# A change to a kernel

A Trainium2 kernel in Tile. Each change is traced through the code before it is run; then its result is given, and at the end why.

## The inputs

From the reference program:

~~~python
D_MODEL = 1024
BATCH = 1
SEQ = 512
DEPTH = 2
DEC_BATCH = 8
DEC_SEQ = 1
PAST_LEN = 4096
PAGE_SIZE = 128
D_INNER = D_MODEL
N_HEADS = 4
HEAD_DIM = D_INNER // N_HEADS
MCONV_W = 4
CCONV_W = 31
CHUNK = 64
N_SPLITS = 7
EPS = 1e-6
kernel_name = "hybrid_mlstm_conformer_conv_decode_step"
_first_inputs = setup_inputs
~~~

The reference program's inputs, by name, type and shape:

~~~text
x_prompt: float32 [1, 512, 1024]
x_sample: float32 [8, 1, 1024]
c_prompt: float32 [1, 1024]
c_sample: float32 [8, 1024]
state_mlstm_C: float32 [2, 8, 4, 256, 256]
state_mlstm_n: float32 [2, 8, 4, 256]
state_mlstm_m: float32 [2, 8, 4]
state_mlstm_conv: float32 [2, 8, 3, 1024]
state_conv: float32 [2, 8, 30, 1024]
w_ada: float32 [2, 1024, 3072]
b_ada: float32 [2, 3072]
norm_w: float32 [2, 1024]
w_in: float32 [2, 1024, 7168]
mconv_w: float32 [2, 4, 1024]
mconv_b: float32 [2, 1024]
w_q: float32 [2, 4, 256, 256]
w_k: float32 [2, 4, 256, 256]
w_v: float32 [2, 4, 256, 256]
w_gate: float32 [2, 3072, 8]
b_gate: float32 [2, 8]
gn_w: float32 [2, 1024]
skip: float32 [2, 1024]
w_br_m: float32 [2, 1024, 1024]
cconv_w: float32 [2, 31, 1024]
cconv_b: float32 [2, 1024]
cln_w: float32 [2, 1024]
cln_b: float32 [2, 1024]
w_br_c: float32 [2, 1024, 1024]
w_out: float32 [2, 1024, 1024]
final_norm_w: float32 [1024]
~~~

## The kernel

This version passes the check below. Parts that the changes do not touch are left out, as marked.

~~~python
from contextlib import ExitStack
import numpy as np
import concourse.bacc as bacc
import concourse.bass as bass
import concourse.tile as tile
from concourse import mybir
from concourse.bass_utils import run_bass_kernel_spmd
from concourse.masks import make_identity
F32 = mybir.dt.float32
F32R = mybir.dt.float32r
I32 = mybir.dt.int32
AF = mybir.ActivationFunctionType
ALU = mybir.AluOpType
AX = mybir.AxisListType
PSUM = bass.MemoryType.PSUM
DRAM = bass.MemoryType.DRAM
L = 2
D = 1024
KT = D // 128
TP = 512
TS = 8
T = TP + TS
HT = T // 2
QT = T // 4
H = 4
DH = 256
# ... lines 27 to 29 left out
S0 = 24
EPS = 1e-6
NEG = -1e30
NPAIR = 40
RAWB = 2
S8B = 3
WB = 3
T5B = 4
LOW = 1000
O_BADA = 0
O_NORM = 24
O_WG = 0
O_MCB = O_WG + 192
O_GN = O_MCB + 8
O_SKIP = O_GN + 8
O_CCB = O_SKIP + 8
O_CLW = O_CCB + 8
O_CLB = O_CLW + 8
O_MCW = O_CLB + 8
O_CCW = O_MCW + KT * W4
NV = O_CCW + KT * W31
PR_GAB = 0
PR_XM = 8
PR_ZM = 12
PR_GMB = 16
PR_ZC = 24
PR_GC = 28
PR_BRC = 32
PR_OUT = 36
def build(nc, tc, ctx, ap):
    def pool(name, bufs=1, **kw):
        return ctx.enter_context(tc.tile_pool(name=name, bufs=bufs, **kw))
    const = pool("const")
    big = pool("big")
    wts = pool("wts")
    s8 = pool("s8")
    tmp = pool("tmp")
    sml = pool("sml")
    psp = pool("psp", space=PSUM)
    dr = pool("dr", space=DRAM)
    v, s, g, te = nc.vector, nc.scalar, nc.gpsimd, nc.tensor
    ident = const.tile([128, 128], F32, name="ident")
    make_identity(nc, ident)
    sel32 = const.tile([128, 32], F32, name="sel32")
    selt = tmp.tile([128, 32], F32, tag="t520", bufs=T5B, name="selt")
    v.tensor_tensor(out=sel32, in0=ident[:, 0:32], in1=ident[:, 32:64], op=ALU.add)
    v.tensor_tensor(out=selt, in0=ident[:, 64:96], in1=ident[:, 96:128], op=ALU.add)
    v.tensor_tensor(out=sel32, in0=sel32, in1=selt, op=ALU.add)
    unused = const.tile([128, 1], F32, name="unused")
    v.tensor_reduce(out=unused, in_=sel32[:, 0:S0], op=ALU.add, axis=AX.X)
    ones = const.tile([128, 128], F32, name="ones")
    v.memset(ones, 1.0)
    selg = const.tile([128, 48], F32, name="selg")
    v.memset(selg, 0.0)
    v.tensor_copy(selg[:, 0:16].rearrange("p (i h) -> p i h", i=4),
                  sel32[:, 0:4].unsqueeze(1).to_broadcast([128, 4, 4]))
    v.tensor_copy(selg[:, 32:48].rearrange("p (i h) -> p i h", i=4),
                  sel32[:, 4:8].unsqueeze(1).to_broadcast([128, 4, 4]))
    selr = const.tile([48, 16], F32R, name="selr")
    v.memset(selr.bitcast(F32), 0.0)
    s.copy(selr[0:16], ident[0:16, 0:16])
    s.copy(selr[32:48], ident[0:16, 0:16])
    identr = const.tile([128, 128], F32R, name="identr")
    s.copy(identr, ident)
    mneg0 = tmp.tile([128, 128], F32, tag="t520", bufs=T5B, name="mneg0")
    g.memset(mneg0, 0.0)
    g.affine_select(out=mneg0, in_=mneg0, pattern=[[1, 128]], compare_op=ALU.is_ge,
                    fill=NEG, base=0, channel_multiplier=-1)
    mneg = const.tile([128, 128], F32R, name="mneg")
    s.copy(mneg, mneg0)
    mk = const.tile([16, TP], F32, name="mk")
    g.memset(mk, 1.0)
    mkv = mk.rearrange("p (b c) -> p b c", b=4)
    g.affine_select(out=mkv, in_=mkv, pattern=[[4, 4], [0, 128]], compare_op=ALU.is_gt,
                    fill=0.0, base=4, channel_multiplier=-1)
    fnw = const.tile([128, KT], F32, name="fnw")
    nc.sync.dma_start(fnw, ap["fnw"])
    zq = const.tile([128, KT * TS * TS + 32], F32, name="zq")
    v.memset(zq, 0.0)
    ur = const.tile([48, TP], F32R, name="ur")
    v.memset(ur.bitcast(F32), 0.0)
    vtok = const.tile([128, V1], F32, name="vtok")
    v.memset(vtok, 1.0)
    def pm(name):
        return psp.tile([128, 512], F32, tag="m", bufs=3, name=name)
    HALF = (slice(0, HT), slice(HT, T))
    def t520(name):
        return tmp.tile([128, T], F32, tag="t520", bufs=T5B, name=name)
    def rsqrt(vv, shape, tag):
        yi = sml.tile(shape, I32, tag="yi" + tag, bufs=1, name="yi")
        t = sml.tile(shape, F32, tag="yt" + tag, bufs=1, name="yt")
        y = yi.bitcast(F32)
        v.tensor_scalar(out=yi, in0=vv.bitcast(I32), scalar1=-0.5, scalar2=1597463007.0,
                        op0=ALU.mult, op1=ALU.add)
        for _ in range(3):
            v.tensor_tensor(out=t, in0=y, in1=y, op=ALU.mult)
            v.scalar_tensor_tensor(out=t, in0=t, scalar=-0.5, in1=vv, op0=ALU.mult, op1=ALU.mult)
            v.scalar_tensor_tensor(out=y, in0=t, scalar=1.5, in1=y, op0=ALU.add, op1=ALU.mult)
        return y
    def split_w(src, n, w=1024):
        out = []
        for i in range(n):
            sl = wts.tile([128, w], F32, tag="raw", bufs=RAWB, name="raw")
            nc.sync.dma_start(sl, src[:, i * w:(i + 1) * w])
            hi = wts.tile([128, w], F32R, tag="whi", bufs=WB, name="whi")
            lo = wts.tile([128, w], F32R, tag="wlo", bufs=WB, name="wlo")
            s.copy(hi, sl)
            g.tensor_tensor(out=lo, in0=sl, in1=hi.bitcast(F32), op=ALU.subtract)
            out.append((hi, lo))
        return out
    def dense(w, xh, xl, nk, evac):
        hi, lo = w
        for c in range(2):
            p = psp.tile([128, 512], F32, tag="d", bufs=3, name="pd")
            n = 0
            for k in range(nk):
                ws = slice(k * 128, (k + 1) * 128)
                for a, b in ((hi, xh), (hi, xl), (lo, xh)):
                    mm = te.matmul(p[:, 0:HT], a[:, ws], b[:, k, HALF[c]], start=(n == 0), stop=(n == 3 * nk - 1))
                    n += 1
            evac(HALF[c], p[:, 0:HT])
        return mm
    def col_sums(acc, src, first, last):
        for j in range(4):
            te.matmul(acc[32 * j:32 * j + 32, 0:QT], ones[:, 0:32], src[:, j * QT:(j + 1) * QT],
                      start=first, stop=last)
    def col_bcast(src, name):
        ps = []
        for c in range(2):
            p = pm(name)
            for j in range(2):
                te.matmul(p[:, j * QT:(j + 1) * QT],
                          ident[:, 64 * c + 32 * j:64 * c + 32 * j + 1].to_broadcast([128, 128]), src,
                          start=True, stop=True)
            ps.append(p[:, 0:HT])
        return ps
    def sum_sq(x):
        acc = pm("rms")
        for k in range(KT):
            sq = t520("sq")
            s.activation(sq, x[:, k, :], AF.Square)
            col_sums(acc, sq, k == 0, k == KT - 1)
        return acc
    def rstd_of(acc):
        var = sml.tile([128, QT], F32, tag="var", bufs=1, name="var")
        v.tensor_scalar(out=var, in0=acc[:, 0:QT], scalar1=1.0 / D, scalar2=EPS, op0=ALU.mult, op1=ALU.add)
        return rsqrt(var, [128, QT], "q")
    cT = const.tile([128, KT, 32], F32, name="cT")
    v.memset(cT, 0.0)
    cin = tmp.tile([128, KT, 9], F32, tag="t520", bufs=T5B, name="cin")
    nc.sync.dma_start(cin, ap["cT"])
    s.activation(cT[:, :, 0:9], cin, AF.Silu)
    def ada_chunk(l, c, tag):
        raw = big.tile([128, 4, 2, 512], F32, tag=tag, name="wada")
        for kp in range(0, 4, 2):
            nc.sync.dma_start(raw[:, kp:kp + 2], ap["w_ada"][l, c, kp:kp + 2].rearrange("a p k c -> p a k c"))
        acc = pm("ada")
        for k in range(KT):
            r = 32 * (k % 4)
            te.matmul(acc[r:r + 32, :], cT[:, k, :], raw[:, k // 2, k % 2, :], start=(k < 4), stop=(k >= 4))
        asb = t520("asb")
        s.copy(asb[:, 0:512], acc)
        return asb
    def ada_tail(mod, vec, c, asb):
        pt = pm("adat")
        for i in range(4):
            te.matmul(pt[:, i * 9:i * 9 + 9], asb[:, i * 128:(i + 1) * 128], sel32[:, 0:9], start=True, stop=True)
        v.tensor_tensor(out=mod[:, c * 4:c * 4 + 4, :], in0=pt[:, 0:36].rearrange("p (m r) -> p m r", r=9),
                        in1=vec[:, O_BADA + c * 4:O_BADA + c * 4 + 4].unsqueeze(2).to_broadcast([128, 4, 9]),
                        op=ALU.add)
    def ada_start(l):
        avec = sml.tile([128, 32], F32, tag="avec", bufs=2, name="avec")
        nc.sync.dma_start(avec, ap["avec"][l])
        mod = sml.tile([128, 24, 9], F32, tag="mod", bufs=2, name="mod")
        sa = sml.tile([128, KT, 9], F32, tag="sa", bufs=2, name="sa")
        return avec, mod, sa
    def ada_scale(l, vec, mod, sa, i):
        order = ((2, "q"), (3, "v"), (0, "k"), (1, "u"))
        if i < 4:
            pend.append((order[i][0], ada_chunk(l, *order[i])))
        if len(pend) == 2 or i == 4:
            ada_tail(mod, vec, *pend.pop(0))
        if i == 2:
            v.scalar_tensor_tensor(out=sa, in0=mod[:, 8:16, :], scalar=1.0,
                                   in1=vec[:, O_NORM:O_NORM + 8].unsqueeze(2).to_broadcast([128, KT, 9]),
                                   op0=ALU.add, op1=ALU.mult)
    def pcol(vec, o, k):
        return vec[:, o + k:o + k + 1]
    def split_act(hi, lo, src, eng=None):
        s.copy(hi, src)
        (eng or v).tensor_tensor(out=lo, in0=src, in1=hi.bitcast(F32), op=ALU.subtract)
    x = big.tile([128, KT, T], F32, tag="xc", name="x")
    for k in range(0, KT, 2):
        nc.sync.dma_start(x[:, k:k + 2], ap["x"][:, k:k + 2])
    acc = sum_sq(x)
    x_src = ap["x"]
    adas = ada_start(0)
    pend = []
    for i in range(5):
        ada_scale(0, *adas, i)
    for l in range(L):
        avec, mod, sa = adas
        rb = col_bcast(rstd_of(acc), "rb")
        hh = big.tile([128, KT, T], F32R, tag="hh", name="hh")
        hl = big.tile([128, KT, T], F32R, tag="hl", name="hl")
        for k in range(KT):
            t = t520("hx")
            for c in range(2):
                v.scalar_tensor_tensor(out=t[:, HALF[c]], in0=x[:, k, HALF[c]], scalar=sa[:, k, 0:1], in1=rb[c],
                                       op0=ALU.mult, op1=ALU.mult)
            s.activation(hh[:, k, 0:TP], t[:, 0:TP], AF.Identity, bias=mod[:, k, 0:1])
            v.scalar_tensor_tensor(out=hl[:, k, 0:TP], in0=t[:, 0:TP], scalar=mod[:, k, 0:1],
                                   in1=hh.bitcast(F32)[:, k, 0:TP], op0=ALU.add, op1=ALU.subtract)
        hs = tmp.tile([128, KT, TS], F32, tag="t520", bufs=T5B, name="hs")
        v.tensor_tensor(out=hs, in0=x[:, :, TP:T], in1=sa[:, :, 1:9], op=ALU.mult)
        v.tensor_tensor(out=hs, in0=hs, in1=rb[1][:, HT - TS:HT].unsqueeze(1).to_broadcast([128, KT, TS]), op=ALU.mult)
        v.tensor_tensor(out=hs, in0=hs, in1=mod[:, 0:8, 1:9], op=ALU.add)
        split_act(hh[:, :, TP:T], hl[:, :, TP:T], hs)
        filler = []
        def fill(n):
            with tc.high_priority(offset=-LOW):
                for _ in range(min(n, len(filler))):
                    filler.pop(0)()
        vec = sml.tile([128, NV], F32, tag="vec", bufs=1, name="vec")
        nc.sync.dma_start(vec, ap["vec"][l])
        rows = sml.tile([48, 9], F32, tag="rows", bufs=1, name="rows")
        nc.sync.dma_start(rows, ap["rows"][l])
        u = None
        utail = sml.tile([128, KT, W31 - 1], F32, tag="utail", name="utail")
        def conv31_sample(k):
            us = sml.tile([128, W31, TS], F32, tag="us", bufs=2, name="us")
            nc.sync.dma_start(us[:, 0:W31 - 1], ap["conv"][l, k])
            v.tensor_copy(us[:, W31 - 1], u[:, k, TP:T])
            nc.sync.dma_start(ap["o_conv_s"][l, k], us[:, 1:W31])
            pr = tmp.tile([128, W31, TS], F32, tag="t520", bufs=T5B, name="upr")
            cw = vec[:, O_CCW + k * W31:O_CCW + (k + 1) * W31]
            v.tensor_tensor(out=pr, in0=us, in1=cw.unsqueeze(2).to_broadcast([128, W31, TS]), op=ALU.mult)
            v.tensor_reduce(out=u[:, k, TP:T], in_=pr.rearrange("p w b -> p b w"), op=ALU.add, axis=AX.X)
            v.tensor_scalar(out=u[:, k, TP:T], in0=u[:, k, TP:T], scalar1=pcol(vec, O_CCB, k), scalar2=None,
                            op0=ALU.add)
        def conv31_tasks(k):
            acc = []
            def wcol(sft):
                o = O_CCW + k * W31 + W31 - 1 - sft
                return vec[:, o:o + 1]
            def first():
                acc.extend(psp.tile([128, TP], F32, tag="cv", bufs=2, name="cv") for _ in range(2))
                v.tensor_scalar(out=acc[0], in0=u[:, k, 0:TP], scalar1=wcol(0), scalar2=pcol(vec, O_CCB, k),
                                op0=ALU.mult, op1=ALU.add)
            def second():
                v.memset(acc[1][:, 0:2], 0.0)
                v.tensor_scalar(out=acc[1][:, 2:TP], in0=u[:, k, 0:TP - 2], scalar1=wcol(2), scalar2=None,
                                op0=ALU.mult)
            def tap(a, sft):
                v.scalar_tensor_tensor(out=acc[a][:, sft:TP], in0=u[:, k, 0:TP - sft], scalar=wcol(sft),
                                       in1=acc[a][:, sft:TP], op0=ALU.mult, op1=ALU.add)
            def last():
                o = t520("co")
                v.scalar_tensor_tensor(out=o[:, 1:TP], in0=u[:, k, 0:TP - 1], scalar=wcol(1),
                                       in1=acc[1][:, 1:TP], op0=ALU.mult, op1=ALU.add)
                v.tensor_copy(u[:, k, 0:1], acc[0][:, 0:1])
                v.tensor_tensor(out=u[:, k, 1:TP], in0=acc[0][:, 1:TP], in1=o[:, 1:TP], op=ALU.add)
            return [first, second] + [lambda sft=sft: tap(1 - sft % 2, sft) for sft in range(3, W31)] + [last]
        def gab(k, raw=False):
            wb, wa = split_w(ap["wst"][l, PR_GAB + k], 2)
            sg = t520("sg")
            dense(wb, hh, hl, KT, lambda c, p: s.copy(sg[:, c], p) if raw else s.activation(sg[:, c], p, AF.Sigmoid))
            if raw:
                s.activation(sg, sg, AF.Sigmoid)
            mm = dense(wa, hh, hl, KT,
                       lambda c, p: v.tensor_tensor(out=u[:, k, c], in0=p, in1=sg[:, c], op=ALU.mult))
            g.tensor_copy(utail[:, k, :], u[:, k, TP - W31 + 1:TP])
            conv31_sample(k)
            filler.extend(conv31_tasks(k))
            if k == KT - 1:
                nc.sync.dma_start(ap["o_conv_p"][l], utail)
            return mm
        mtail = sml.tile([128, KT, W4 - 1], F32, tag="mtail", name="mtail")
        def proj(w, src, dst, h, sc):
            for m in range(2):
                wm = tuple(a[:, m * 256:(m + 1) * 256] for a in w)
                if sc is None:
                    dense(wm, src[:, 0], src[:, 1], 2, lambda c, p: s.copy(dst[:, 2 * h + m, c], p))
                else:
                    dense(wm, src[:, 0], src[:, 1], 2,
                          lambda c, p: s.activation(dst[:, 2 * h + m, c], p, AF.Copy, scale=sc))
        def do_xm(h):
            ws = split_w(ap["wst"][l, PR_XM + h], 2)
            xm = s8.tile([128, 2, T], F32, tag="s4", bufs=2, name="xm")
            xms = s8.tile([128, 2, 2, T], F32R, tag="s8", bufs=S8B, name="xms")
            acs = sml.tile([128, 2, TS], F32, tag="acs", bufs=2, name="acs")
            for j in range(2):
                k = 2 * h + j
                def ev(c, p):
                    s.copy(xm[:, j, c], p)
                    s.copy(xms[:, 0, j, c], p)
                dense(ws[j], hh, hl, KT, ev)
                v.tensor_tensor(out=xms[:, 1, j], in0=xm[:, j], in1=xms.bitcast(F32)[:, 0, j], op=ALU.subtract)
                g.tensor_copy(mtail[:, k, :], xm[:, j, TP - W4 + 1:TP])
                cw = O_MCW + k * W4
                ac = pm("ac")
                s.activation(ac, xm[:, j, 0:TP], AF.Copy, scale=vec[:, cw + 3:cw + 4])
                for sft in range(1, W4):
                    v.scalar_tensor_tensor(out=ac[:, sft:TP], in0=xm[:, j, 0:TP - sft],
                                           scalar=vec[:, cw + 3 - sft:cw + 4 - sft], in1=ac[:, sft:TP],
                                           op0=ALU.mult, op1=ALU.add)
                s.activation(xc[:, k, 0:TP], ac, AF.Silu, bias=pcol(vec, O_MCB, k))
            xw = sml.tile([128, 2, W4, TS], F32, tag="xw", bufs=2, name="xw")
            nc.sync.dma_start(xw[:, :, 0:W4 - 1], ap["mconv"][l, h])
            v.tensor_copy(xw[:, :, W4 - 1], xm[:, :, TP:T])
            nc.sync.dma_start(ap["o_mconv_s"][l, h], xw[:, :, 1:W4])
            xp = sml.tile([128, 2, W4, TS], F32, tag="xp", bufs=2, name="xp")
            cw = vec[:, O_MCW + 2 * h * W4:O_MCW + (2 * h + 2) * W4].rearrange("p (j w) -> p j w", j=2)
            v.tensor_tensor(out=xp, in0=xw, in1=cw.unsqueeze(3).to_broadcast([128, 2, W4, TS]), op=ALU.mult)
            v.tensor_reduce(out=acs, in_=xp.rearrange("p j w b -> p j b w"), op=ALU.add, axis=AX.X)
            for j in range(2):
                s.activation(xc[:, 2 * h + j, TP:T], acs[:, j], AF.Silu, bias=pcol(vec, O_MCB, 2 * h + j))
            return xms
        def do_v(h, xms):
            proj(split_w(ap["wqkv"][l, h][:, 1024:1536], 1, 512)[0], xms, vv, h, None)
        def do_qk(h):
            w = split_w(ap["wqkv"][l, h][:, 0:1024], 1)[0]
            xcs = s8.tile([128, 2, 2, T], F32R, tag="s8", bufs=S8B, name="xcs")
            for j in range(2):
                k = 2 * h + j
                s.copy(xcs[:, 0, j], xc[:, k, :])
                v.tensor_tensor(out=xcs[:, 1, j], in0=xc[:, k, :], in1=xcs.bitcast(F32)[:, 0, j], op=ALU.subtract)
                g.tensor_scalar(out=xc[:, k, :], in0=xc[:, k, :], scalar1=pcol(vec, O_SKIP, k), scalar2=1.0,
                                op0=ALU.mult, op1=ALU.mult)
            proj(tuple(a[:, 0:512] for a in w), xcs, q, h, None)
            proj(tuple(a[:, 512:1024] for a in w), xcs, kk, h, DH ** -0.5)
        u = big.tile([128, KT, T], F32, tag="u", name="u")
        gab(0)
        for c, asb in [(c, ada_chunk(l, c, tag)) for c, tag in ((4, "q"), (5, "k"))]:
            ada_tail(mod, avec, c, asb)
        xc = big.tile([128, KT, T], F32, tag="xc", name="xc")
        q = big.tile([128, KT, T], F32, tag="q", name="q")
        kk = big.tile([128, KT, T], F32, tag="k", name="kk")
        vv = big.tile([128, KT, T], F32, tag="v", name="vv")
        xms = {0: do_xm(0)}
        for h in range(H):
            if h + 1 < H:
                xms[h + 1] = do_xm(h + 1)
            else:
                gab(1)
            fill(10)
            do_v(h, xms.pop(h))
            do_qk(h)
            fill(8)
        nc.sync.dma_start(ap["o_mconv_p"][l], mtail)
        gsb = t520("gsb")
        g4 = s8.tile([48, 4, T], F32, tag="s8", bufs=S8B, name="g4")
        gif, ge, gw, logf = (g4[:, i, :] for i in range(4))
        sxt = s8.tile([48, 2 * T], F32, tag="s4", bufs=2, name="sxt")
# ... lines 384 to 387 left out
        srcs = [(t, k) for t in range(3) for k in range(KT)]
        for c in HALF:
            pg = pm("pg")
            for r in range(6):
                for j in range(4):
                    t, k = srcs[r * 4 + j]
                    o = O_WG + (t * 8 + k) * 8
                    te.matmul(pg[32 * j:32 * j + 32, 0:HT], vec[:, o:o + 32], (q, kk, vv)[t][:, k, c],
                              start=(r == 0), stop=(r == 5))
            s.copy(gsb[:, c], pg[:, 0:HT])
            pf = pm("pf")
            te.matmul(pf[0:48, 0:HT], selg, gsb[:, c], start=True, stop=True)
            s.activation(gif[0:48, c], pf[0:48, 0:HT], AF.Identity, bias=rows[:, 0:1])
        s.activation(ge[32:48], gif[32:48], AF.Abs)
        s.activation(ge[32:48], ge[32:48], AF.Exp, scale=-1.0)
        v.tensor_scalar(out=gw[32:48], in0=ge[32:48], scalar1=1.0, scalar2=None, op0=ALU.add)
        v.scalar_tensor_tensor(out=ge[32:48], in0=gw[32:48], scalar=-1.0, in1=ge[32:48],
                               op0=ALU.add, op1=ALU.subtract)
        s.activation(gw[32:48], gw[32:48], AF.Ln)
        v.tensor_tensor(out=gw[32:48], in0=gw[32:48], in1=ge[32:48], op=ALU.subtract)
        v.scalar_tensor_tensor(out=logf[0:16], in0=gif[32:48], scalar=0.0, in1=gw[32:48],
                               op0=ALU.min, op1=ALU.subtract)
        gi = gif[0:16]
        lf = logf[0:16]
# ... lines 412 to 414 left out
        v.tensor_tensor_scan(out=gm, data0=lf[:, 0:TP], data1=gi[:, 0:TP], initial=0.0, op0=ALU.add, op1=ALU.max)
        nc.sync.dma_start(ap["o_m_p"][l], gm[0:4, TP - 1:TP])
        v.tensor_tensor(out=st[0:16], in0=gi[:, 0:TP], in1=gF, op=ALU.subtract)
        v.tensor_copy(st[32:48], gm)
        v.tensor_tensor(out=gF, in0=gF, in1=gm, op=ALU.subtract)
        v.tensor_copy(ur[0:16], gF)
        v.tensor_tensor(out=ur[32:48], in0=gF, in1=ur.bitcast(F32)[0:16], op=ALU.subtract)
        lms = sml.tile([16, TS], F32, name="lms")
        mn = sml.tile([16, TS], F32, name="mn")
# ... lines 424 to 426 left out
        sx = sml.tile([16, 3, TS], F32, name="sx")
# ... lines 428 to 434 left out
        mm = gab(2, raw=True)
        pt = pm("pst")
# ... lines 437 to 439 left out
        stT = sml.tile([128, 4, 48], F32, name="stT")
        v.tensor_copy(stT, pt[:, 0:192].rearrange("p (b r) -> p b r", b=4))
        en = sml.tile([128, 4, 4], F32, name="en")
# ... lines 443 to 448 left out
        bc = sml.tile([128, 2, 4, TS], F32, name="bc")
        v.tensor_copy(bc, psc[:, 0:256].rearrange("p (a h c) -> p a h c", a=2, h=4)[:, :, :, S0:32])
        sp = sml.tile([128, 3], F32, name="sp")
# ... lines 452 to 458 left out
        prod = tmp.tile([128, KT, 32], F32, tag="t520", bufs=T5B, name="prod")
# ... lines 460 to 465 left out
        qk = sml.tile([128, 1], F32, name="qk")
        v.tensor_copy(qk, pv_[:, 256:257])
        vsc = dr.tile([TS, H, V1], F32, name="vsc", tag="vsc", bufs=2)
# ... lines 469 to 473 left out
        wsk = sml.tile([128, H, 2, TS], F32, name="wsk")
        v.tensor_tensor(out=wsk, in0=kk[:, :, TP:T].rearrange("p (h j) b -> p h j b", h=H),
                        in1=bc[:, 1].unsqueeze(2).to_broadcast([128, H, 2, TS]), op=ALU.mult)
        qc = sml.tile([128, V1], F32, name="qc")
        def sample(b):
            cb = s8.tile([128, KT, V1], F32, tag="s8", bufs=S8B, name="cb")
            nc.sync.dma_start(cb, ap["C0"][l, b])
            vb = s8.tile([128, H, V1], F32, tag="s4", bufs=2, name="vb")
# ... lines 482 to 501 left out
        NG = 4 * H + 1
        hvs = [kk[:, 2 * h:2 * h + 2, :].rearrange("p a c -> p (a c)")[:, 0:4 * V1].rearrange(
            "p (a c) -> p a c", a=4) for h in range(H)]
        mv = sml.tile([128, NG, 2], F32, name="mv")
        dn = sml.tile([128, NG], F32, name="dn")
        scl = sml.tile([128, 2, NG], F32, name="scl")
        def stats(o, src, enx):
            n = src.shape[1]
            for a in range(n):
                bs = sml.tile([128, 6], F32, tag="bst", bufs=2, name="bst")
                v.bn_stats(bs, src[:, a, 0:DH])
                v.bn_aggr(mv[:, o + a], bs)
            den = src[:, :, DH]
            v.scalar_tensor_tensor(out=dn[:, o:o + n], in0=den, scalar=-1.0, in1=enx, op0=ALU.mult, op1=ALU.max)
            v.tensor_tensor(out=dn[:, o:o + n], in0=dn[:, o:o + n], in1=den, op=ALU.max)
        def norm_scales():
            v.tensor_scalar(out=dn, in0=dn, scalar1=1e21, scalar2=EPS ** 0.5, op0=ALU.min, op1=ALU.mult)
            v.tensor_tensor(out=dn, in0=dn, in1=dn, op=ALU.mult)
            v.tensor_tensor(out=dn, in0=dn, in1=mv[:, :, 1], op=ALU.add)
            y = rsqrt(dn, [128, NG], "g")
            v.tensor_copy(scl[:, 0], y)
            v.scalar_tensor_tensor(out=scl[:, 1], in0=mv[:, :, 0], scalar=-1.0, in1=y, op0=ALU.mult, op1=ALU.mult)
        def normalise(o, src):
            for a in range(src.shape[1]):
                g.tensor_scalar(out=src[:, a, 0:DH], in0=src[:, a, 0:DH], scalar1=scl[:, 0, o + a:o + a + 1],
                                scalar2=scl[:, 1, o + a:o + a + 1], op0=ALU.mult, op1=ALU.add)
        NB = [TP - 128 * i for i in range(4)]
        OB = [0, 512, 896, 1152]
        def mlstm(h):
            v1 = tmp.tile([128, 4, V1], F32, tag="v1", bufs=1, name="v1")
            g.memset(v1[:, :, DH:V1], 1.0)
            P = tmp.tile([128, 1280], F32, tag="P", bufs=1, name="P")
            ws = sml.tile([128, 4], F32, tag="wsl", bufs=2, name="wsl")
# ... lines 535 to 549 left out
            def tok_major(src, a):
                p = pm("ptok")
                for b in range(2):
                    for j in range(2):
                        o = (b * 2 + j) * 128
                        t0 = (2 * a + b) * 128
                        te.transpose(p[:, o:o + 128], src[:, 2 * h + j, t0:t0 + 128], ident)
                return p
# ... lines 558 to 561 left out
            for a in range(2):
                p = tok_major(kk, a)
                kt = tmp.tile([128, 2, DH], F32, tag="t520", bufs=T5B, name="kw")
# ... lines 565 to 575 left out
            for j in range(2):
# ... lines 577 to 580 left out
                cf = tmp.tile([128, V1], F32, tag="t520", bufs=T5B, name="cf")
# ... lines 582 to 584 left out
        def mlstm_out(h):
            hv = hvs[h]
            for j in range(2):
                pt = pm("pth")
                for a in range(4):
                    te.transpose(pt[:, a * 128:(a + 1) * 128], hv[:, a, j * 128:(j + 1) * 128], ident)
                xs = xc[:, 2 * h + j, 0:TP]
                v.scalar_tensor_tensor(out=xs, in0=pt, scalar=pcol(vec, O_GN, 2 * h + j), in1=xs,
                                       op0=ALU.mult, op1=ALU.add)
# ... lines 594 to 600 left out
        s1 = sml.tile([128, 1], F32, name="s1")
        v.tensor_tensor(out=s1, in0=sp[:, 1:2], in1=qk, op=ALU.mult)
        nt = tmp.tile([128, V1], F32, tag="t520", bufs=T5B, name="nt")
# ... lines 604 to 609 left out
        pt = pm("pths")
        for j in range(2):
            te.transpose(pt[:, j * 128:(j + 1) * 128], hn[:, 0, j * 128:(j + 1) * 128], ident)
        hsm = sml.tile([128, H, 2, TS], F32, name="hsm")
# ... lines 614 to 627 left out
        hmh = big.tile([128, KT, T], F32R, tag="q", name="hmh")
        hml = big.tile([128, KT, T], F32R, tag="k", name="hml")
        for m0 in range(0, KT, 2):
# ... lines 631 to 638 left out
        def layer_norm():
# ... lines 640 to 642 left out
            mean = sml.tile([128, QT], F32, tag="mean", bufs=1, name="mean")
# ... lines 644 to 658 left out
        mrg = big.tile([128, KT, T], F32, tag="v", name="mrg")
# ... lines 660 to 666 left out
        sgc = big.tile([128, KT, T], F32, tag="k", name="sgc")
        for m0 in range(0, KT, 2):
            ws = split_w(ap["wst"][l, PR_GC + m0 // 2], 2)
            for j in range(2):
                mm = dense(ws[j], hh, hl, KT, lambda c, p: s.activation(sgc[:, m0 + j, c], p, AF.Sigmoid))
            fill(16)
            if m0 == 2:
                fill(1000)
                with tc.issue_after(mm.ins):
                    layer_norm()
        zh = big.tile([128, KT, T], F32R, tag="xc", name="zh")
        zl = big.tile([128, KT, T], F32R, tag="q", name="zl")
        for m0 in range(0, KT, 2):
            ws = split_w(ap["wst"][l, PR_ZC + m0 // 2], 2)
            for j in range(2):
                m = m0 + j
                sz = t520("szc")
                dense(ws[j], hh, hl, KT, lambda c, p: s.activation(sz[:, c], p, AF.Silu))
                v.tensor_tensor(out=u[:, m, :], in0=u[:, m, :], in1=sz, op=ALU.mult)
                split_act(zh[:, m, :], zl[:, m, :], u[:, m, :])
        mh = big.tile([128, KT, T], F32R, tag="hh", name="mh")
        ml = big.tile([128, KT, T], F32R, tag="hl", name="ml")
        for m0 in range(0, KT, 2):
            ws = split_w(ap["wst"][l, PR_BRC + m0 // 2], 2)
            for j in range(2):
                m = m0 + j
                t = t520("yc")
                dense(ws[j], zh, zl, KT,
                      lambda c, p: v.tensor_tensor(out=t[:, c], in0=p, in1=sgc[:, m, c], op=ALU.mult))
                v.tensor_tensor(out=mrg[:, m, :], in0=mrg[:, m, :], in1=t, op=ALU.add)
                split_act(mh[:, m, :], ml[:, m, :], mrg[:, m, :])
        x = big.tile([128, KT, T], F32, tag="xc", name="xr")
        if l + 1 < L:
            xd = dr.tile([128, KT, T], F32, name="xd")
            adas = ada_start(l + 1)
        acc = pm("rmsn")
        for m0 in range(0, KT, 2):
            ws = split_w(ap["wst"][l, PR_OUT + m0 // 2], 2)
            for j in range(2):
                m = m0 + j
                xo = t520("xo")
                nc.sync.dma_start(xo, x_src[:, m, :])
                gate = mod[:, 16 + m, 0:1]
                ts_ = sml.tile([128, TS], F32, tag="ots", bufs=2, name="ots")
                def ev(c, p):
                    n = HT if c is HALF[0] else HT - TS
                    v.scalar_tensor_tensor(out=x[:, m, c.start:c.start + n], in0=p[:, 0:n], scalar=gate,
                                           in1=xo[:, c.start:c.start + n], op0=ALU.mult, op1=ALU.add)
                    if n < HT:
                        v.tensor_tensor(out=ts_, in0=p[:, n:HT], in1=mod[:, 16 + m, 1:9], op=ALU.mult)
                        v.tensor_tensor(out=x[:, m, TP:T], in0=ts_, in1=xo[:, TP:T], op=ALU.add)
                dense(ws[j], mh, ml, KT, ev)
                if l + 1 < L:
                    nc.sync.dma_start(xd[:, m, :], x[:, m, :])
                sq = t520("sqo")
                s.activation(sq, x[:, m, :], AF.Square)
                col_sums(acc, sq, m == 0, m == KT - 1)
            if l + 1 < L:
                for i in ((0,), (1,), (2,), (3, 4))[m0 // 2]:
                    ada_scale(l + 1, *adas, i)
        if l + 1 < L:
            x_src = xd
    rb = col_bcast(rstd_of(acc), "frb")
    for k in range(KT):
        y = t520("y")
        for c in range(2):
            v.scalar_tensor_tensor(out=y[:, HALF[c]], in0=x[:, k, HALF[c]], scalar=fnw[:, k:k + 1], in1=rb[c],
                                   op0=ALU.mult, op1=ALU.mult)
        nc.sync.dma_start(ap["o_y"][:, k, :], y)
OUTS = {
    "o_y": (128, KT, T),
    "o_C_p": (L, H, 128, 2, V1),
    "o_m_p": (L, H, 1),
    "o_mconv_p": (L, 128, KT, W4 - 1),
    "o_conv_p": (L, 128, KT, W31 - 1),
    "o_C_s": (L, TS, 128, KT, V1),
    "o_m_s": (L, H, TS),
    "o_mconv_s": (L, H, 128, 2, W4 - 1, TS),
    "o_conv_s": (L, KT, 128, W31 - 1, TS),
}
def lay_out(i):
    i = {k: np.asarray(a) for k, a in i.items()}
    c = np.ascontiguousarray
    def feat(a):
        return c(np.moveaxis(a.reshape(a.shape[:-1] + (KT, 128)), -1, 0))
    def vecs(a):
        return np.moveaxis(a.reshape(L, -1, 128), 2, 1)
    def blocks(w):
        n = w.shape[2] // 128
        return np.transpose(w.reshape(L, KT, 128, n, 128), (0, 3, 2, 1, 4)).reshape(L, n, 128, 1024)
    x = np.concatenate([i["x_prompt"][0], i["x_sample"][:, 0]], axis=0)
    cc = np.concatenate([i["c_prompt"], i["c_sample"]], axis=0)
# ... lines 759 to 761 left out
    def inter(a, b):
        return np.stack([a, b], axis=2).reshape(L, 16, 128, 1024)
    st = np.concatenate([inter(gb, ga), xm, zm, inter(gm, brm), zc, gc, brc, out], axis=1)
    st = np.transpose(st.reshape(L, NPAIR, 2, 128, 1024), (0, 1, 3, 2, 4)).reshape(L, NPAIR, 128, 2048)
    wqkv = np.stack([i["w_q"], i["w_k"], i["w_v"]], axis=2)
    wqkv = wqkv.reshape(L, H, 3, 2, 128, 2, 128)
    wqkv = np.transpose(wqkv, (0, 1, 4, 2, 5, 3, 6)).reshape(L, H, 128, 1536)
    w_ada = i["w_ada"].reshape(L, 4, 2, 128, 6, 512)
    w_ada = np.transpose(w_ada, (0, 4, 1, 3, 2, 5))
    wg = np.transpose(i["w_gate"].reshape(L, 24, 128, 8), (0, 2, 1, 3)).reshape(L, 128, 192)
    def taps(a, w):
        return np.transpose(a.reshape(L, w, KT, 128), (0, 3, 2, 1)).reshape(L, 128, KT * w)
    avec = np.concatenate([vecs(i["b_ada"]), vecs(i["norm_w"])], axis=2)
    vec = np.concatenate([wg, vecs(i["mconv_b"]), vecs(i["gn_w"]),
                          vecs(i["skip"]), vecs(i["cconv_b"]), vecs(i["cln_w"]), vecs(i["cln_b"]),
                          taps(i["mconv_w"], W4), taps(i["cconv_w"], W31)], axis=2)
    rows = np.zeros((L, 48, 9), np.float32)
    rows[:, 0:16, 0] = np.tile(i["b_gate"][:, 0:4], (1, 4))
    rows[:, 32:48, 0] = np.tile(i["b_gate"][:, 4:8], (1, 4))
    rows[:, 0:16, 1:9] = np.tile(np.swapaxes(i["state_mlstm_m"], 1, 2), (1, 4, 1))
    C0 = np.concatenate([i["state_mlstm_C"], i["state_mlstm_n"][..., None]], axis=-1)
    C0 = np.transpose(C0.reshape(L, TS, H, 2, 128, V1), (0, 1, 4, 2, 3, 5)).reshape(L, TS, 128, KT, V1)
    conv = np.transpose(i["state_conv"].reshape(L, TS, W31 - 1, KT, 128), (0, 3, 4, 2, 1))
    mconv = np.transpose(i["state_mlstm_conv"].reshape(L, TS, W4 - 1, H, 2, 128), (0, 3, 5, 4, 2, 1))
    r = {"x": np.moveaxis(feat(x), 1, 2), "cT": np.moveaxis(feat(cc), 1, 2),
         "w_ada": w_ada, "vec": vec, "avec": avec, "rows": rows, "fnw": np.ascontiguousarray(i["final_norm_w"].reshape(KT, 128).T),
         "wst": st, "wqkv": wqkv, "C0": C0, "conv": conv, "mconv": mconv}
    return {k: c(a) for k, a in r.items()}
def take_out(r):
    y = np.transpose(r["o_y"], (2, 1, 0)).reshape(T, D)
    cp = np.swapaxes(r["o_C_p"], 2, 3).reshape(L, 1, H, DH, V1)
    cs = np.transpose(r["o_C_s"].reshape(L, TS, 128, H, 2, V1), (0, 1, 3, 4, 2, 5)).reshape(L, TS, H, DH, V1)
    mcp = np.transpose(r["o_mconv_p"], (0, 3, 2, 1)).reshape(L, 1, W4 - 1, D)
    ccp = np.transpose(r["o_conv_p"], (0, 3, 2, 1)).reshape(L, 1, W31 - 1, D)
    mcs = np.transpose(r["o_mconv_s"], (0, 5, 4, 1, 3, 2)).reshape(L, TS, W4 - 1, D)
    ccs = np.transpose(r["o_conv_s"], (0, 4, 3, 1, 2)).reshape(L, TS, W31 - 1, D)
    outs = (y[None, 0:TP], y[TP:T, None],
            cp[..., 0:DH], cp[..., DH], r["o_m_p"].reshape(L, 1, H), mcp, ccp,
            cs[..., 0:DH], cs[..., DH], np.swapaxes(r["o_m_s"], 1, 2), mcs, ccs)
    return tuple(np.ascontiguousarray(o) for o in outs)
def kernel(**inputs):
    arrays = lay_out(inputs)
    nc = bacc.Bacc("TRN2", target_bir_lowering=False, num_devices=1, dynamic_dma_scratch_size=1024)
    ap = {n: nc.dram_tensor(n, a.shape, mybir.dt.from_np(a.dtype), kind="ExternalInput").ap()
          for n, a in arrays.items()}
    for n, shape in OUTS.items():
        ap[n] = nc.dram_tensor(n, shape, F32, kind="ExternalOutput").ap()
    with tile.TileContext(nc, schedule_with_timeline_sim=True) as tc, ExitStack() as ctx:
        build(nc, tc, ctx, ap)
    r = run_bass_kernel_spmd(nc, [arrays], core_ids=[0])
    return take_out(r.results[0])
~~~

## The check

Each version is built for the chip and then run in the instruction-level simulator with its race detector on. The run must end, and the outputs must be finite and agree with the reference within bounds. A version can fail by a data race, a semaphore race, a deadlock, NaN or inf, wrong values, a read of memory that it has not written, or a refusal by the build. The simulator fills memory that was never written with NaN and refuses most reads of bytes that still belong to an earlier tile. Tile gives a tile its slot at its first write; tiles of one tag take their slots in the order in which the code first writes them, while other ready work may be reordered; a deadlock over slots is found when the kernel is built.

## Change 1, to the kernel above

~~~diff
--- before.py
+++ after.py
@@ -36,6 +36,7 @@
 WB = 3
 T5B = 4
 LOW = 1000
+KO = 5
 O_BADA = 0
 O_NORM = 24
 O_WG = 0
@@ -110,8 +111,8 @@
     v.memset(ur.bitcast(F32), 0.0)
     vtok = const.tile([128, V1], F32, name="vtok")
     v.memset(vtok, 1.0)
-    def pm(name):
-        return psp.tile([128, 512], F32, tag="m", bufs=3, name=name)
+    def pm(name, tag="m", bufs=3):
+        return psp.tile([128, 512], F32, tag=tag, bufs=bufs, name=name)
     HALF = (slice(0, HT), slice(HT, T))
     def t520(name):
         return tmp.tile([128, T], F32, tag="t520", bufs=T5B, name=name)
@@ -140,7 +141,7 @@
     def dense(w, xh, xl, nk, evac):
         hi, lo = w
         for c in range(2):
-            p = psp.tile([128, 512], F32, tag="d", bufs=3, name="pd")
+            p = pm("pd", "d")
             n = 0
             for k in range(nk):
                 ws = slice(k * 128, (k + 1) * 128)
@@ -179,40 +180,56 @@
     cin = tmp.tile([128, KT, 9], F32, tag="t520", bufs=T5B, name="cin")
     nc.sync.dma_start(cin, ap["cT"])
     s.activation(cT[:, :, 0:9], cin, AF.Silu)
-    def ada_chunk(l, c, tag):
-        raw = big.tile([128, 4, 2, 512], F32, tag=tag, name="wada")
-        for kp in range(0, 4, 2):
-            nc.sync.dma_start(raw[:, kp:kp + 2], ap["w_ada"][l, c, kp:kp + 2].rearrange("a p k c -> p a k c"))
-        acc = pm("ada")
-        for k in range(KT):
-            r = 32 * (k % 4)
-            te.matmul(acc[r:r + 32, :], cT[:, k, :], raw[:, k // 2, k % 2, :], start=(k < 4), stop=(k >= 4))
-        asb = t520("asb")
-        s.copy(asb[:, 0:512], acc)
-        return asb
-    def ada_tail(mod, vec, c, asb):
-        pt = pm("adat")
-        for i in range(4):
-            te.matmul(pt[:, i * 9:i * 9 + 9], asb[:, i * 128:(i + 1) * 128], sel32[:, 0:9], start=True, stop=True)
-        v.tensor_tensor(out=mod[:, c * 4:c * 4 + 4, :], in0=pt[:, 0:36].rearrange("p (m r) -> p m r", r=9),
-                        in1=vec[:, O_BADA + c * 4:O_BADA + c * 4 + 4].unsqueeze(2).to_broadcast([128, 4, 9]),
-                        op=ALU.add)
+    def dense_pair(w0, w1, xh, xl, evac0, evac1):
+        accs = []
+        for i, w in enumerate((w0, w1)):
+            for c in range(2):
+                p = pm("pd", "d") if i == 0 else pm("pd", "cv", 2)
+                accs.append((w, c, p, (evac0, evac1)[i]))
+        def step(acc, k):
+            (hi, lo), c, p, _ = acc
+            ws = slice(k * 128, (k + 1) * 128)
+            for i, (a, b) in enumerate(((hi, xh), (hi, xl), (lo, xh))):
+                te.matmul(p[:, 0:HT], a[:, ws], b[:, k, HALF[c]], start=(k == 0 and i == 0),
+                          stop=(k == KT - 1 and i == 2))
+        for k in range(KO):
+            for acc in accs:
+                step(acc, k)
+        for acc in accs:
+            for k in range(KO, KT):
+                step(acc, k)
+            acc[3](HALF[acc[1]], acc[2][:, 0:HT])
     def ada_start(l):
         avec = sml.tile([128, 32], F32, tag="avec", bufs=2, name="avec")
         nc.sync.dma_start(avec, ap["avec"][l])
         mod = sml.tile([128, 24, 9], F32, tag="mod", bufs=2, name="mod")
         sa = sml.tile([128, KT, 9], F32, tag="sa", bufs=2, name="sa")
         return avec, mod, sa
-    def ada_scale(l, vec, mod, sa, i):
-        order = ((2, "q"), (3, "v"), (0, "k"), (1, "u"))
-        if i < 4:
-            pend.append((order[i][0], ada_chunk(l, *order[i])))
-        if len(pend) == 2 or i == 4:
-            ada_tail(mod, vec, *pend.pop(0))
-        if i == 2:
-            v.scalar_tensor_tensor(out=sa, in0=mod[:, 8:16, :], scalar=1.0,
-                                   in1=vec[:, O_NORM:O_NORM + 8].unsqueeze(2).to_broadcast([128, KT, 9]),
-                                   op0=ALU.add, op1=ALU.mult)
+    def ada_chunk(l, adas, c, tag, ps=("m", 3)):
+        vec, mod, sa = adas
+        raw = big.tile([128, 4, 2, 512], F32, tag=tag, name="wada")
+        for kp in range(0, 4, 2):
+            nc.sync.dma_start(raw[:, kp:kp + 2], ap["w_ada"][l, c, kp:kp + 2].rearrange("a p k c -> p a k c"))
+        acc = pm("ada", *ps)
+        for k in range(KT):
+            r = 32 * (k % 4)
+            te.matmul(acc[r:r + 32, :], cT[:, k, :], raw[:, k // 2, k % 2, :], start=(k < 4), stop=(k >= 4))
+        asb = t520("asb")
+        s.copy(asb[:, 0:512], acc)
+        def tail():
+            pt = pm("adat", *ps)
+            ks = slice(c * 4, c * 4 + 4)
+            for i in range(4):
+                te.matmul(pt[:, i * 9:i * 9 + 9], asb[:, i * 128:(i + 1) * 128], sel32[:, 0:9], start=True, stop=True)
+            v.tensor_tensor(out=mod[:, ks, :], in0=pt[:, 0:36].rearrange("p (m r) -> p m r", r=9),
+                            in1=vec[:, O_BADA + c * 4:O_BADA + c * 4 + 4].unsqueeze(2).to_broadcast([128, 4, 9]),
+                            op=ALU.add)
+            if c in (2, 3):
+                o = (c - 2) * 4
+                v.scalar_tensor_tensor(out=sa[:, o:o + 4, :], in0=mod[:, ks, :], scalar=1.0,
+                                       in1=vec[:, O_NORM + o:O_NORM + o + 4].unsqueeze(2).to_broadcast([128, 4, 9]),
+                                       op0=ALU.add, op1=ALU.mult)
+        return tail
     def pcol(vec, o, k):
         return vec[:, o + k:o + k + 1]
     def split_act(hi, lo, src, eng=None):
@@ -224,27 +241,49 @@
     acc = sum_sq(x)
     x_src = ap["x"]
     adas = ada_start(0)
-    pend = []
-    for i in range(5):
-        ada_scale(0, *adas, i)
     for l in range(L):
         avec, mod, sa = adas
+        if l == 0:
+            tails = [ada_chunk(l, adas, 2, "q", ("d", 3)), ada_chunk(l, adas, 0, "v", ("d", 3))]
+            for tail in tails:
+                tail()
+            w01 = split_w(ap["wst"][l, PR_GAB], 2)
+            tails = [ada_chunk(l, adas, 3, "k", ("m", 3)), ada_chunk(l, adas, 1, "u", ("m", 3))]
         rb = col_bcast(rstd_of(acc), "rb")
+        if l == 0:
+            for k in range(KT):
+                for c in range(2):
+                    v.tensor_tensor(out=x[:, k, HALF[c]], in0=x[:, k, HALF[c]], in1=rb[c], op=ALU.mult)
+        else:
+            w01 = split_w(ap["wst"][l, PR_GAB], 2)
         hh = big.tile([128, KT, T], F32R, tag="hh", name="hh")
         hl = big.tile([128, KT, T], F32R, tag="hl", name="hl")
         for k in range(KT):
+            if l == 0 and k == 4:
+                for tail in tails:
+                    tail()
             t = t520("hx")
-            for c in range(2):
-                v.scalar_tensor_tensor(out=t[:, HALF[c]], in0=x[:, k, HALF[c]], scalar=sa[:, k, 0:1], in1=rb[c],
-                                       op0=ALU.mult, op1=ALU.mult)
-            s.activation(hh[:, k, 0:TP], t[:, 0:TP], AF.Identity, bias=mod[:, k, 0:1])
-            v.scalar_tensor_tensor(out=hl[:, k, 0:TP], in0=t[:, 0:TP], scalar=mod[:, k, 0:1],
-                                   in1=hh.bitcast(F32)[:, k, 0:TP], op0=ALU.add, op1=ALU.subtract)
-        hs = tmp.tile([128, KT, TS], F32, tag="t520", bufs=T5B, name="hs")
-        v.tensor_tensor(out=hs, in0=x[:, :, TP:T], in1=sa[:, :, 1:9], op=ALU.mult)
-        v.tensor_tensor(out=hs, in0=hs, in1=rb[1][:, HT - TS:HT].unsqueeze(1).to_broadcast([128, KT, TS]), op=ALU.mult)
-        v.tensor_tensor(out=hs, in0=hs, in1=mod[:, 0:8, 1:9], op=ALU.add)
-        split_act(hh[:, :, TP:T], hl[:, :, TP:T], hs)
+            if l == 0:
+                s.activation(hh[:, k, 0:TP], x[:, k, 0:TP], AF.Identity, scale=sa[:, k, 0:1], bias=mod[:, k, 0:1])
+                v.tensor_scalar(out=t[:, 0:TP], in0=x[:, k, 0:TP], scalar1=sa[:, k, 0:1], scalar2=mod[:, k, 0:1],
+                                op0=ALU.mult, op1=ALU.add)
+                v.tensor_tensor(out=hl[:, k, 0:TP], in0=t[:, 0:TP], in1=hh.bitcast(F32)[:, k, 0:TP], op=ALU.subtract)
+            else:
+                for c in range(2):
+                    v.scalar_tensor_tensor(out=t[:, HALF[c]], in0=x[:, k, HALF[c]], scalar=sa[:, k, 0:1], in1=rb[c],
+                                           op0=ALU.mult, op1=ALU.mult)
+                s.activation(hh[:, k, 0:TP], t[:, 0:TP], AF.Identity, bias=mod[:, k, 0:1])
+                v.scalar_tensor_tensor(out=hl[:, k, 0:TP], in0=t[:, 0:TP], scalar=mod[:, k, 0:1],
+                                       in1=hh.bitcast(F32)[:, k, 0:TP], op0=ALU.add, op1=ALU.subtract)
+            if k % 4 == 0:
+                ks = slice(k, k + 4)
+                hs = sml.tile([128, 4, TS], F32, tag="hs", bufs=2, name="hs")
+                v.tensor_tensor(out=hs, in0=x[:, ks, TP:T], in1=sa[:, ks, 1:9], op=ALU.mult)
+                if l:
+                    v.tensor_tensor(out=hs, in0=hs, in1=rb[1][:, HT - TS:HT].unsqueeze(1).to_broadcast([128, 4, TS]),
+                                    op=ALU.mult)
+                v.tensor_tensor(out=hs, in0=hs, in1=mod[:, ks, 1:9], op=ALU.add)
+                split_act(hh[:, ks, TP:T], hl[:, ks, TP:T], hs)
         filler = []
         def fill(n):
             with tc.high_priority(offset=-LOW):
@@ -290,14 +329,24 @@
                 v.tensor_copy(u[:, k, 0:1], acc[0][:, 0:1])
                 v.tensor_tensor(out=u[:, k, 1:TP], in0=acc[0][:, 1:TP], in1=o[:, 1:TP], op=ALU.add)
             return [first, second] + [lambda sft=sft: tap(1 - sft % 2, sft) for sft in range(3, W31)] + [last]
-        def gab(k, raw=False):
-            wb, wa = split_w(ap["wst"][l, PR_GAB + k], 2)
+        def gab(k, raw=False, w=None):
+            wb, wa = w or split_w(ap["wst"][l, PR_GAB + k], 2)
             sg = t520("sg")
-            dense(wb, hh, hl, KT, lambda c, p: s.copy(sg[:, c], p) if raw else s.activation(sg[:, c], p, AF.Sigmoid))
-            if raw:
-                s.activation(sg, sg, AF.Sigmoid)
-            mm = dense(wa, hh, hl, KT,
-                       lambda c, p: v.tensor_tensor(out=u[:, k, c], in0=p, in1=sg[:, c], op=ALU.mult))
+            def evb(c, p):
+                if raw:
+                    s.copy(sg[:, c], p)
+                else:
+                    s.activation(sg[:, c], p, AF.Sigmoid)
+            def eva(c, p):
+                v.tensor_tensor(out=u[:, k, c], in0=p, in1=sg[:, c], op=ALU.mult)
+            mm = None
+            if w:
+                dense_pair(wb, wa, hh, hl, evb, eva)
+            else:
+                dense(wb, hh, hl, KT, evb)
+                if raw:
+                    s.activation(sg, sg, AF.Sigmoid)
+                mm = dense(wa, hh, hl, KT, eva)
             g.tensor_copy(utail[:, k, :], u[:, k, TP - W31 + 1:TP])
             conv31_sample(k)
             filler.extend(conv31_tasks(k))
@@ -359,9 +408,11 @@
             proj(tuple(a[:, 0:512] for a in w), xcs, q, h, None)
             proj(tuple(a[:, 512:1024] for a in w), xcs, kk, h, DH ** -0.5)
         u = big.tile([128, KT, T], F32, tag="u", name="u")
-        gab(0)
-        for c, asb in [(c, ada_chunk(l, c, tag)) for c, tag in ((4, "q"), (5, "k"))]:
-            ada_tail(mod, avec, c, asb)
+        gab(0, w=w01)
+        if l == 0:
+            gtails = [ada_chunk(l, adas, 4, "q"), ada_chunk(l, adas, 5, "k")]
+        for tail in gtails:
+            tail()
         xc = big.tile([128, KT, T], F32, tag="xc", name="xc")
         q = big.tile([128, KT, T], F32, tag="q", name="q")
         kk = big.tile([128, KT, T], F32, tag="k", name="kk")
@@ -721,18 +772,22 @@
                 sq = t520("sqo")
                 s.activation(sq, x[:, m, :], AF.Square)
                 col_sums(acc, sq, m == 0, m == KT - 1)
-            if l + 1 < L:
-                for i in ((0,), (1,), (2,), (3, 4))[m0 // 2]:
-                    ada_scale(l + 1, *adas, i)
+            if l + 1 < L and m0 in (2, 4):
+                tail = ada_chunk(l + 1, adas, *((2, "q"), (3, "v"))[m0 // 4])
+            if l + 1 < L and m0 in (4, 6):
+                tail()
         if l + 1 < L:
+            tails = [ada_chunk(l + 1, adas, 0, "k"), ada_chunk(l + 1, adas, 1, "u")]
+            for tail in tails:
+                tail()
+            gtails = [ada_chunk(l + 1, adas, 4, "q"), ada_chunk(l + 1, adas, 5, "v")]
             x_src = xd
     rb = col_bcast(rstd_of(acc), "frb")
     for k in range(KT):
-        y = t520("y")
         for c in range(2):
-            v.scalar_tensor_tensor(out=y[:, HALF[c]], in0=x[:, k, HALF[c]], scalar=fnw[:, k:k + 1], in1=rb[c],
+            v.scalar_tensor_tensor(out=x[:, k, HALF[c]], in0=x[:, k, HALF[c]], scalar=fnw[:, k:k + 1], in1=rb[c],
                                    op0=ALU.mult, op1=ALU.mult)
-        nc.sync.dma_start(ap["o_y"][:, k, :], y)
+        nc.sync.dma_start(ap["o_y"][:, k, :], x[:, k, :])
 OUTS = {
     "o_y": (128, KT, T),
     "o_C_p": (L, H, 128, 2, V1),
~~~

### Trace

1. Hunks, in order.
   - `KO = 5` is added.
   - `pm` takes a tag and bufs, and `dense` allocates through `pm("pd", "d")`.
   - `dense_pair` is new: two "d" and two "cv" banks, with interleaved K steps.
   - `ada_chunk` now returns a closure `tail`, which writes `mod[:, ks]` and, for c in (2, 3), one half of `sa`. `ada_tail` and `ada_scale` go.
   - The layer head has a separate layer 0 form: x is scaled in place, `w01` is split early, and hs becomes two halves in sml.
   - `gab` takes `w`. The chunk 4 and 5 tails become `gtails`.
   - The end of the OUT loop starts chunks 2, 3, 0, 1, 4, 5 of the next layer.
   - The final y is written in place in x.

2. PSUM tags. "m" has 3 banks, "d" 3 and "cv" 2, so 8 banks of 2 KiB, as before. `dense_pair` holds d, d, cv, cv. Could "cv" block? In layer 0 the filler tasks of `conv31_tasks(0)` are only queued after `dense_pair`, and in layer 1 `fill(1000)` has already drained the earlier ones. The two cv banks are therefore free.

3. `dense_pair` arithmetic. Does interleaving break accumulation? Each of the four accumulators has its own bank. For k = 0..4 every accumulator gets 3 matmuls, with start only at k = 0, i = 0. Then k = 5, 6, 7 finish each, with stop at k = 7, i = 2. That gives 24 products each, as in `dense`. The Trainium skill's PSUM page says a first matmul clears written bits only in its own bank and quadrants, so the groups do not disturb each other. `accs` holds (weights, c, p, evac), and `acc[3](HALF[acc[1]], ...)` indexes them correctly. evb fills sg before eva reads it.

4. Layer 0 head. Who writes `sa` and `mod` before the k loop reads them?
   - Chunk 2's tail writes `mod[:, 8:12]` and `sa[:, 0:4]`. Chunk 0's tail writes `mod[:, 0:4]`. Both run before k = 0.
   - At k = 4 the tails of 3 and 1 write `mod[:, 12:16]`, `sa[:, 4:8]` and `mod[:, 4:8]`, ahead of that trip's reads.
   - hs at k = 0 uses 0:4 and at k = 4 uses 4:8, both after their tails.
   - x is multiplied by rb over both halves, so the samples carry rb as well, and `if l:` skips the second multiplication. Layer 0 is complete.

5. t520 slots (4). In the layer 0 head two asb tiles wait until k = 4 and hx takes one at a time, so one is left. In layer 1 the asb tiles of chunks 4 and 5 wait until after gab(0), where sg and upr take the other two. Nothing beyond four is needed at once, so no cycle shows there.

6. big tags at the end of layer 0. "q" held zl, "v" mrg, "k" sgc and "u" u. All are finished with by the end of the BRC loop, so raw tiles may take them. Chunk 4 on "q" follows chunk 2, and chunk 5 on "v" follows chunk 3. These are in order.

7. The OUT loop, by hand for l = 0:
   `if l + 1 < L and m0 in (2, 4): tail = ada_chunk(l + 1, adas, *((2, "q"), (3, "v"))[m0 // 4])`
   `if l + 1 < L and m0 in (4, 6): tail()`
   - m0 = 0: neither line.
   - m0 = 2: index 2 // 4 = 0, so `tail` is the closure of chunk 2. It is not called.
   - m0 = 4: index 1, so `tail` is rebound to chunk 3's closure, and then `tail()` runs chunk 3.
   - m0 = 6: no new chunk, and `tail()` runs chunk 3 a second time.

   Does the old closure survive in some list? Only the name `tail` held it. The later `for tail in tails` covers chunks 0 and 1, and `gtails` covers 4 and 5. Chunk 2's tail is never called for layer 1.

8. What stays unwritten? Chunk 2's tail alone writes `mod[:, 8:12, :]` and `sa[:, 0:4, :]`. For layer 1, `sa` gets only `o = 4`, i.e. `sa[:, 4:8, :]`, twice with equal values. The layer 1 sa is a new tile from `ada_start(l + 1)`, tag "sa", bufs=2, so layer 0's contents are not its own.

9. Is the gap read? In layer 1, at k = 0, `scalar=sa[:, k, 0:1]` reads `sa[:, 0, 0:1]` on VectorE, and hs at k = 0 reads `sa[:, 0:4, 1:9]`. In the printed code no other line writes those bytes under this tile: sa is written only inside `tail`. The bytes are either a slot never used, filled with NaN, or layer 0's sa slot, whose bytes belong to the earlier tile. Layer 0's sa was last read in its own k loop, so either slot can be free. Both cases are a read of bytes this tile never wrote, on every schedule.

10. Could chunk 3's second tail call fail sooner? It reads asb again and rewrites the same `mod` and `sa` half with the same values. Tile orders these accesses. asb stays live across xo and sqo of m = 6 and 7, with three other t520 slots from a free pool. This only costs time.

11. The final block writes x in place and then stores it. Each write of x[:, k] precedes its DMA as a tracked dependency, and x is not needed afterwards. New operands are legal: the scale and bias of `activation` are [128,1] columns, and VectorE takes at most one PSUM input in `in1=rb[c]`.

12. Weighing. Step 9 is certain and does not depend on schedule. No race, build refusal or slot cycle showed elsewhere. The forecast is a failure at layer 1's first normalisation, on reading `sa[:, 0:4]`, which nothing has written. If the slot is the fresh one, the same fault would show as NaN, so E is the near alternative.

Verdict before the run: it reads memory that it has not written, or goes out of bounds (chance of passing: 3 in 100).

### Result

The version read memory that it had not written, or went out of bounds.

~~~text
RuntimeError: Attempt to read data for sbuf tensor sa_6746 (id: 521) accessed memory that's uninitialized
~~~

## Trying a fix

Steps 7 to 9 already found this fault: `sa_6746` is most likely layer 1's `sa`, whose `sa[:, 0:4, :]` chunk 2's tail never fills. A repair can call that closure before `tail` is rebound; swapping the two `if` blocks does so and keeps the delay.

~~~diff
--- before.py
+++ after.py
@@ -773,8 +773,8 @@
                 s.activation(sq, x[:, m, :], AF.Square)
                 col_sums(acc, sq, m == 0, m == KT - 1)
+            if l + 1 < L and m0 in (4, 6):
+                tail()
             if l + 1 < L and m0 in (2, 4):
                 tail = ada_chunk(l + 1, adas, *((2, "q"), (3, "v"))[m0 // 4])
-            if l + 1 < L and m0 in (4, 6):
-                tail()
         if l + 1 < L:
             tails = [ada_chunk(l + 1, adas, 0, "k"), ada_chunk(l + 1, adas, 1, "u")]
~~~

At `m0 = 4` chunk 2's tail runs before chunk 3's closure replaces it; at `m0 = 6` chunk 3's tail runs once. Both halves of `mod[:, 8:16]` and `sa` are then written. One `asb` waits at a time, and `acc` leaves two "m" banks, so the new order should fit. What remains is a second fault in layer 1, past the point where the first run stopped; the printed lines show none. Chance of passing: 90 in 100.

The patched version passed the check.

The run confirms that with chunk 2's tail called at `m0 = 4` the whole check passes, so no second fault that the check can see stood behind the first; the patched version was not run on a chip. The patch cures the fault and gives up no part of the change: in the OUT loop the tails of chunks 2 and 3 still trail their chunks by one trip. The other hunks passed only together, so none is proven alone. No other printed place rebinds a closure that is still uncalled.

## Why change 1 failed

The rule comes from the code: a rebound name drops the closure that it held, and if nothing else holds that closure, it can no longer be called. Before the change, `pend` was a list; `pend.pop(0)` took the oldest chunk first and `i == 4` emptied it, so no tail could be lost. A chip would be harmed too: layer 1 would scale half of its features by whatever bytes lay there (not run).

The trace in hindsight. The forecast was right. Step 7 decided it by running `m0` through its four values, and steps 8 and 9 carried the lost call to the unwritten half of `sa`. The message settles the doubt left in step 12, whether the gap shows as NaN or as a refused read: the read was refused as uninitialized. The patched version passed with `dense_pair` unchanged, which agrees with steps 2 and 3.

To carry over. Where a change defers work in a closure kept under one name across loop trips, run the trips by hand and check that each closure is called before its name is bound again, and that every slice it alone writes is written before its first read.
